# A change to a kernel

A Trainium2 kernel in raw Bass. Each change is traced through the code before it is run; then its result is given, and at the end why.

## The inputs

From the reference program:

~~~python
D_MODEL = 1024
BATCH = 1
SEQ = 128
DEPTH = 2
DEC_BATCH = 1
DEC_SEQ = 512
PAST_LEN = 128
GRID_W = 64
N_HEADS = 8
N_KV = 2
HEAD_DIM = 64
GQA = N_HEADS // N_KV
WINDOW = 128
BLOCK = 128
ATT_SCALE = HEAD_DIM ** -0.5
ROPE_BASE = 10000.0
ROPE_PAIRS = HEAD_DIM // 4
DN_HEADS = 4
DK = 128
DV = 128
DN_CONV = 5
CHUNK = 64
N_DIR = 2
ATT_Q = N_HEADS * HEAD_DIM
ATT_KV = N_KV * HEAD_DIM
DN_QK = DN_HEADS * DK
DN_V = DN_HEADS * DV
DN_CONV_CH = 2 * DN_QK + DN_V
MIX_WIDTH = ATT_Q + DN_V
IN_DIM = ATT_Q + 2 * ATT_KV + DN_CONV_CH + DN_V + 2 * N_DIR * DN_HEADS
SPLIT_POINTS = (ATT_Q, ATT_Q + ATT_KV, ATT_Q + 2 * ATT_KV, ATT_Q + 2 * ATT_KV + DN_CONV_CH,
                ATT_Q + 2 * ATT_KV + DN_CONV_CH + DN_V,
                ATT_Q + 2 * ATT_KV + DN_CONV_CH + DN_V + N_DIR * DN_HEADS)
N_EXPERTS = 16
N_GROUPS = 4
EXPERTS_PER_GROUP = N_EXPERTS // N_GROUPS
TOP_K = 2
D_FF = 512
EPS = 1e-6
kernel_name = "hybrid_swa_gdn_grouped_moe_diffusion_step"
~~~

The reference program's inputs, by name, type and shape:

~~~text
x_prompt: float32 [1, 128, 1024]
x_sample: float32 [1, 512, 1024]
cache_k: float32 [1, 2, 128, 2, 64]
cache_v: float32 [1, 2, 128, 2, 64]
state_dn: float32 [1, 2, 2, 4, 128, 128]
c: float32 [1, 1024]
c_ctx: float32 [1024]
w_ada: float32 [2, 1024, 6144]
b_ada: float32 [2, 6144]
norm_attn: float32 [2, 1024]
norm_ffn: float32 [2, 1024]
w_in: float32 [2, 1024, 2832]
conv_w: float32 [2, 5, 1536]
a_log: float32 [2, 2, 4]
dt_bias: float32 [2, 2, 4]
q_norm: float32 [2, 64]
k_norm: float32 [2, 64]
sink: float32 [2, 8]
o_norm: float32 [2, 128]
w_out: float32 [2, 1024, 1024]
router_w: float32 [1024, 16]
router_bias: float32 [16]
w_gate: float32 [2, 16, 1024, 512]
w_up: float32 [2, 16, 1024, 512]
w_down: float32 [2, 16, 512, 1024]
~~~

## The kernel

This version passes the check below. Parts that the changes do not touch are left out, as marked.

~~~python
from contextlib import ExitStack
import concourse.bass as bass
from concourse import mybir
import math
import numpy as np
ALU = mybir.AluOpType
ACT = mybir.ActivationFunctionType
AX = mybir.AxisListType
F32 = mybir.dt.float32
I32 = mybir.dt.int32
F32R = mybir.dt.float32r
P = 128
D = 1024
KD = D // P
DEPTH = 2
SETUP_LAYERS = (0,)
SEQ, DEC_SEQ, PAST = 128, 512, 128
NT = (SEQ + DEC_SEQ) // P
T = NT * P
GRID_W = 64
NH, NKV, HD = 8, 2, 64
GQA = NH // NKV
NDIR, DH, DK = 2, 4, 128
NCONV = 5
CONV_CH = 3 * DH * DK
CT = CONV_CH // P
ATT_Q, ATT_KV = NH * HD, NKV * HD
DNV = DH * DK
Q0, CONV0 = 0, ATT_Q + 2 * ATT_KV
Z0 = CONV0 + CONV_CH
AB0 = Z0 + DNV
IN_DIM = AB0 + 2 * NDIR * DH
NE, NG, EPG = 16, 4, 4
FF = 512
KF = FF // P
EPS = 1e-6
ATT_SCALE = HD ** -0.5
ROPE_BASE, PAIRS = 10000.0, HD // 4
HB = 64
LEVELS = [2, 4, 8, 16, 32]
BF16 = mybir.dt.bfloat16
PIECES, PIECE = 6, 2048
MAXC = 2 * T // P + NE - 1
ZERO = 256
BIG = 1e30
LINE = 2 + SEQ + 4 + DEC_SEQ + 2
OUTL = LINE - 4
LAT = SEQ + 4
# ... lines 49 to 53 left out
def constants():
# ... lines 55 to 76 left out
    at, cols, out = 0, {}, []
    for name, a in parts.items():
        a = np.asarray(a, np.float32)
        cols[name] = (at, at + a.shape[1])
        at += a.shape[1]
        out.append(a)
    return cols, np.ascontiguousarray(np.concatenate(out, axis=1))
# ... lines 84 to 91 left out
class Phase:
    def __init__(self, nc, ctx, name, l=0):
        self.nc, self.ctx, self.name, self.l, self.sems, self.soft = nc, ctx, name, l, [], []
    def sb(self, name, shape, dt=F32):
        return self.ctx.enter_context(self.nc.sbuf_tensor(f"{self.name}_{name}_{self.l}", shape, dt))
    def sem(self, name):
# ... lines 98 to 110 left out
class Chain:
    def __init__(self, eng, sem):
        self.eng, self.sem, self.n = eng, sem, 0
# ... lines 114 to 121 left out
class Modulation:
    ROUNDS, COLS, STRIP = 3, 2048, 32
    def __init__(self, ph, G, A, l, slots, banks, tag, gains=None, rows=None):
        self.G, self.A, self.l, self.ring, self.slots, self.banks = G, A, l, slots, len(slots), banks
        self.rows = ph.sb(tag + "mod", [P, self.ROUNDS, 512]) if rows is None else rows
        self.bias = ph.sb(tag + "ada_bias", [P, self.ROUNDS, 512])
        self.gains = ph.sb(tag + "gains", [P, 512])[:, :] if gains is None else gains
        self.loaded = [ph.sem(f"{tag}ada_loaded{i}") for i in range(self.slots)]
        self.cleared, self.small_in = ph.sem(tag + "ada_cleared"), ph.sem(tag + "ada_small_in")
        self.item_done, self.row_ready, self.rows_out = (ph.sem(tag + n) for n in ("ada_item", "mod_ready", "mod_out"))
# ... lines 132 to 135 left out
        A, l = self.A, self.l
# ... lines 137 to 150 left out
    def pe_item(self, pe, n):
# ... lines 152 to 156 left out
        for j in range(4):
            at = self.STRIP * j
            mm = pe.matmul(self.G.ps[at:at + self.STRIP, bank, :], self.G.condT[:, k, :], self.ring[slot][:, j * 512:(j + 1) * 512],
                           start=(k == 0), stop=(k == KD - 1))
        mm.then_inc(self.item_done, 1)
# ... lines 162 to 173 left out
    def store(self, eng):
        eng.wait_ge(self.row_ready, self.READY)
        dst = self.A.mod_rows[self.l].rearrange("c (r j n) -> c r j n", j=4, n=512)
        for j in range(4):
            eng.dma_start(dst[:, :, j, :], self.rows[self.STRIP * j:self.STRIP * j + 2, :, :]).then_inc(self.rows_out, 16)
        eng.wait_ge(self.rows_out, 16 * 4)
def setup_phase(nc, A, G, layers):
    with ExitStack() as ctx:
        ph = Phase(nc, ctx, "setup")
# ... lines 183 to 187 left out
        const_in, c_in, x_in = ph.sem("const_in"), ph.sem("c_in"), ph.sem("x_in")
        act_c, pe_c, cond_ready = ph.sem("act_c"), ph.sem("pe_c"), ph.sem("cond_ready")
        NITEM = Modulation.ROUNDS * KD
        blocks = ExitStack()
        block = blocks.enter_context(nc.Block())
        @block.sync
        def _(sp):
# ... lines 195 to 207 left out
        def _(pool):
# ... lines 209 to 211 left out
        def _(act):
# ... lines 213 to 219 left out
        def _(pe):
# ... lines 221 to 228 left out
        def _(dve):
# ... lines 230 to 241 left out
            dve.tensor_copy(G.onesb[:, :], G.c("ones"))
            dve.tensor_copy(G.beforeb[:, :], G.c("before"))
            for d, tri in ((0, "upper"), (1, "lower")):
                dve.tensor_scalar(G.maskb[:, d, :], G.c(tri), 1.0, BIG, ALU.subtract, ALU.mult)
# ... lines 246 to 253 stand in the diff
        self.ss = ph.sb("ss", [P, NT])
        self.lnv = ph.sb("lnv", [P, NT])
        self.rstd = ph.sb("rstd", [P, NT])
        self.mod_in, self.sq, self.lns, self.rs = (ph.sem(n) for n in ("mod_in", "sq_done", "ln_done", "rstd_ready"))
        self.scaled, self.h_ready = ph.sem("h_scaled"), ph.sem("h_ready")
        self.turned, self.act_took, self.dve_took = ph.sem("h_turned"), ph.sem("act_took"), ph.sem("dve_took")
    def load(self, eng):
        base = self.which * 3 * D
        eng.dma_start(self.shift[:, :, :], self.A.mod_rows[self.l][:, base:base + D].partition_broadcast(P)).then_inc(self.mod_in, 16)
        eng.dma_start(self.scale[:, :, :], self.A.mod_rows[self.l][:, base + D:base + 2 * D].partition_broadcast(P)).then_inc(self.mod_in, 16)
    def act_stats(self, act):
        G = self.G
        for t in range(NT):
            if t:
                act.wait_ge(self.sq, t)
            act.activation(self.junk, G.x[:, t, :], ACT.Square, accum_out=self.ss[:, t:t + 1]).then_inc(self.sq, 1)
        act.wait_ge(self.sq, NT)
        act.activation(self.lnv[:, :], self.ss[:, :], ACT.Ln, bias=G.eps[:, :], scale=1.0 / D).then_inc(self.lns, 1)
# ... lines 272 to 280 stand in the diff
            dve.wait_ge(self.rs, 1)
            dve.wait_ge(self.mod_in, 32)
        if t >= self.nrow:
            dve.wait_ge(self.turned, 2 * (t - self.nrow) + 2)
        dve.scalar_tensor_tensor(out=self.rows[:, b, :], in0=G.x[:, t, :], scalar=self.rstd[:, t:t + 1],
                                 in1=self.scale[:, c, :], op0=ALU.mult, op1=ALU.mult).then_inc(self.scaled, 1)
        dve.wait_ge(self.scaled, t + 1)
        dve.tensor_tensor(self.rows[:, b, :], self.rows[:, b, :], self.shift[:, c, :], ALU.add).then_inc(self.h_ready, 1)
        if t:
            self.dve_take(dve, t - 1)
# ... lines 291 to 304 stand in the diff
                tr = pe.transpose(self.G.ps[:, 2 * (t % 2) + half, k * P:(k + 1) * P],
                                  self.rows[:, t % self.nrow, at:at + P], self.G.c("ident"))
            tr.then_inc(self.turned, 1)
def projection_phase(nc, l, A, G, M):
    QKH = NH + NKV
# ... lines 310 to 316 stand in the diff
            at[0] += math.prod(shape)
# ... lines 318 to 325 stand in the diff
        xa, lo, hi, nb, lnb = (ph.sb(n, [P, NT, NDIR * DH]) for n in ("xa", "lo", "hi", "nb", "lnb"))
        shift, scale = flat(ada.shift), flat(ada.scale)
        sq = shift[:, 0:2 * OUTL].rearrange("p (a n) -> p a n", a=2)
# ... lines 329 to 339 stand in the diff
            return G.qkv[:, t, 0:QKH * HD].rearrange("p (h d) -> p h d", d=HD)
        NTURN = 2 * NT + 1
        def take_turn(op, eng, n, sem, **kw):
            eng.wait_ge(s_["turn_p"], n + 1)
            bank = G.ps[:, 4 + n % 4, :]
            if n < NT:
                ins = op(M.qT[:, :, n * P:(n + 1) * P], bank.rearrange("p (k n) -> p k n", k=4), **kw)
            else:
# ... lines 348 to 365 stand in the diff
                        sp.dma_start(gain[:, NH:, :], A.k_norm[l:l + 1, :].unsqueeze(1).to_broadcast([P, NKV, HD])).then_inc(s_["small_in"], 16)
                        sp.dma_start(dtb[:, :], A.dt_bias[l:l + 1].rearrange("a d h -> a (d h)").to_broadcast([P, NDIR * DH])).then_inc(s_["small_in"], 16)
                        sp.dma_start(alog[:, :], A.a_log[l:l + 1].rearrange("a d h -> a (d h)").to_broadcast([P, NDIR * DH])).then_inc(s_["small_in"], 16)
                        sp.dma_start(kctx[:, :], A.cache_k[0, l:l + 1].rearrange("a s k d -> (a s) (k d)")).then_inc(s_["ctx_in"], 16)
                sp.wait_ge(s_["k_rows"], 1)
                sp.dma_start(A.new_k[0, l:l + 1].rearrange("a s k d -> (a s) (k d)"), G.qkv[:, 0, ATT_Q:ATT_Q + ATT_KV]).then_inc(s_["kv_out"], 16)
                sp.dma_start(A.new_v[0, l:l + 1].rearrange("a s k d -> (a s) (k d)"), G.qkv[:, 0, ATT_Q + ATT_KV:]).then_inc(s_["kv_out"], 16)
                sp.wait_ge(s_["kv_out"], 32)
# ... lines 374 to 413 stand in the diff
                pe.wait_ge(s_["ctx_in"], 16)
                for n in range(NTURN):
                    if n >= 4:
                        pe.wait_ge(s_["turn_v" if n % 2 else "turn_a"], (n - 4) // 2 + 1)
                    bank = G.ps[:, 4 + n % 4, :]
                    if n < NT:
                        for k in range(GQA):
                            tr = pe.transpose(bank[:, k * P:(k + 1) * P], G.qkv[:, n, 2 * k * HD:2 * (k + 1) * HD], G.c("ident"))
                    else:
                        u = n - NT
                        tr = pe.transpose(bank[:, 0:P], kctx[:, :] if u == NT else G.qkv[:, u, ATT_Q:ATT_Q + ATT_KV], G.c("ident"))
# ... lines 425 to 431 stand in the diff
                    for ct in range(2 * t, min(2 * t + 2, NQK)):
                        pe.wait_ge(s_["norm_sq_done"], ct + 1)
                        if ct >= 2:
                            pe.wait_ge(s_["norm_ln_done"], 2 * (ct - 1))
                        for at, n, b in segs:
                            mm = pe.matmul(G.ps[:, 2 * (ct % 2) + b, 0:n], G.c("ones"), sq[:, ct % 2, at:at + n],
# ... lines 438 to 444 stand in the diff
                pe.wait_ge(s_["norm_ln_done"], 2 * NQK)
                for which, sem, taken in ((2, "vt_p", "v_taken"), (1, "kt_p", "k_taken")):
                    for t in range(NT):
                        if which == 1 and t == 0:
# ... lines 449 to 451 left out
                        for h in range(DH):
                            tr = pe.transpose(G.ps[:, 2 * (which - 1) + t % 2, h * P:(h + 1) * P],
                                              G.qkvT[:, which * DH + h, tok0(t):tok0(t) + P], G.c("ident"))
                        tr.then_inc(s_[sem], 1)
            @block.scalar
            def _(act):
# ... lines 458 to 468 stand in the diff
                    act.activation(G.qkvT[:, ct, :], cvs[:, ct % RC, :], ACT.Silu).then_inc(s_["silu_done"], 1)
                def square(ct):
                    if ct >= 2:
                        act.wait_ge(s_["ss_p"], ct - 1)
                    act.activation(sq[:, ct % 2, :], G.qkvT[:, ct, :], ACT.Square).then_inc(s_["norm_sq_done"], 1)
                def unit(ct):
                    act.wait_ge(s_["ss_p"], ct + 1)
                    if ct:
                        act.wait_ge(s_["normed"], ct)
                    for at, n, b in segs:
# ... lines 479 to 489 stand in the diff
                    if t >= 2:
                        act.wait_ge(s_["head_ss"], t - 1)
                    act.activation(sqh[:, t % 2, :], G.qkv[:, t, 0:QKH * HD], ACT.Square).then_inc(s_["head_sq"], 1)
                act.wait_ge(s_["head_ss"], NT + 1)
                act.activation(rs[:, :, :], ss[:, :, :], ACT.Ln).then_inc(s_["head_ln"], 1)
                act.wait_ge(s_["head_ln"], 1)
                act.activation(rs[:, :, :], rs[:, :, :], ACT.Exp, scale=-0.5).then_inc(s_["head_rs"], 1)
                act.wait_ge(s_["pads"], 1)
                for ct in range(CT):
# ... lines 499 to 515 stand in the diff
                act.activation(lo[:, :, :], lo[:, :, :], ACT.Exp).then_inc(s_["e1"], 1)
                act.activation(alog[:, :], alog[:, :], ACT.Exp).then_inc(s_["ea"], 1)
                act.activation(nb[:, :, :], G.ab[:, :, NDIR * DH:], ACT.Exp, scale=-1.0).then_inc(s_["nbexp"], 1)
                act.wait_ge(s_["e1"], 1)
                act.activation(lo[:, :, :], lo[:, :, :], ACT.Ln, bias=1.0).then_inc(s_["l1"], 1)
# ... lines 521 to 527 stand in the diff
                        unit(ct)
                act.wait_ge(s_["gc_read"], 1)
                act.activation(M.ecum[:, :, :, :], M.cum[:, :, :, :], ACT.Exp).then_inc(s_["exps"], 1)
                act.activation(M.dec[:, :, :, :], M.dec[:, :, :, :], ACT.Exp).then_inc(s_["exps"], 1)
                act.activation(M.gtot[:, :, :, :], M.gtot[:, :, :, :], ACT.Exp).then_inc(s_["exps"], 1)
                for t in range(NT):
                    act.wait_ge(s_["vt_p"], t + 1)
                    act.activation(M.vrow[:, t, :], G.ps[:, 2 + t % 2, :], ACT.Copy).then_inc(s_["v_taken"], 1)
            @block.vector
            def _(dve):
                ch = Chain(dve, s_["chain"])
                def conv(ct):
                    dve.wait_ge(s_["chan_taken"], 2 * (ct + 1))
                    if ct >= RC:
                        dve.wait_ge(s_["silu_done"], ct - RC + 1)
                    for i in range(NCONV):
                        w = cwT[:, i * CT + ct:i * CT + ct + 1]
                        src, out = raw[:, ct % RC, i:i + OUTL], cvs[:, ct % RC, :]
                        if i:
                            dve.wait_ge(s_["conv_step"], ct * (NCONV - 1) + i)
                            ins = dve.scalar_tensor_tensor(out=out, in0=src, scalar=w, in1=out, op0=ALU.mult, op1=ALU.add)
                        else:
                            ins = dve.tensor_scalar(out, src, w, None, ALU.mult)
                        ins.then_inc(s_["conv_done" if i == NCONV - 1 else "conv_step"], 1)
                def head_sums():
                    for t in range(NT):
                        dve.wait_ge(s_["head_sq"], t + 1)
                        dve.tensor_reduce(ss[:, t, :], sqh[:, t % 2, :].rearrange("p (h d) -> p h d", d=HD), AX.X, ALU.add)\
                           .then_inc(s_["head_ss"], 1)
                    dve.wait_ge(s_["head_ss"], NT)
                    dve.tensor_scalar(ss[:, :, :], ss[:, :, :], 1.0 / HD, EPS, ALU.mult, ALU.add).then_inc(s_["head_ss"], 1)
                def head_rows(t):
                    if t == 0:
                        dve.wait_ge(s_["head_rs"], 1)
# ... lines 562 to 564 left out
                    if t == 0:
                        ins.then_inc(s_["k_rows"], 1)
                        dve.wait_ge(s_["k_rows"], 1)
                        dve.tensor_copy(ss[:, 0, 0:1], rs[:, 0, 0:1]).then_inc(s_["prepped"], 1)
# ... lines 569 to 571 left out
                    for ax in range(2):
                        x0, x1 = hv[:, :, ax, 0, :], hv[:, :, ax, 1, :]
                        c0 = (t - 1) * 2 * PAIRS + ax * PAIRS
                        cos, sin = (row(G.c(n)[:, c0:c0 + PAIRS], QKH) for n in ("cos", "sin"))
# ... lines 576 to 579 left out
                        dve.tensor_tensor(x0, rt[:, 0], rt[:, 1], ALU.subtract)
                        ins = dve.tensor_tensor(x1, rt[:, 2], rt[:, 3], ALU.add)
                        if ax:
                            ins.then_inc(s_["prepped"], 1)
                            dve.wait_ge(s_["prepped"], t + 1)
                        else:
                            ch.link(ins)
                def normalize(ct):
                    dve.wait_ge(s_["rn_done"], ct + 1)
# ... lines 589 to 594 stand in the diff
                dve.wait_ge(s_["cw_ready"], 1)
                for ct in range(CT):
                    conv(ct)
                    if 1 <= ct <= NT:
# ... lines 599 to 605 stand in the diff
                ch.link(dve.tensor_scalar(lo[:, :, :], xa[:, :, :], 0.0, None, ALU.min))
                dve.tensor_tensor(lo[:, :, :], lo[:, :, :], hi[:, :, :], ALU.subtract).then_inc(s_["x_ready"], 1)
                dve.wait_ge(s_["l1"], 1)
                dve.wait_ge(s_["ea"], 1)
                ch.link(dve.tensor_tensor(hi[:, :, :], hi[:, :, :], lo[:, :, :], ALU.add))
                ch.link(dve.tensor_tensor(hi[:, :, :], hi[:, :, :], row(alog[:, :], NT), ALU.mult))
# ... lines 612 to 614 left out
                for d in range(NDIR):
                    ch.link(dve.tensor_copy(M.beta[:, d, :, :], nb[:, :, d * DH:(d + 1) * DH]))
                    ins = dve.tensor_scalar(M.g[:, d, :, :], hi[:, :, d * DH:(d + 1) * DH], -1.0, None, ALU.mult)
# ... lines 618 to 626 left out
                dve.tensor_tensor(M.dec[:, :, :, :], M.gtot[:, :, :, :], M.cum[:, :, :, :], ALU.subtract).then_inc(s_["gc_read"], 1)
                for d in range(NDIR):
# ... lines 629 to 636 left out
def mixer_phase(nc, l, A, G, M):
# ... lines 638 to 641 left out
    with ExitStack() as ctx:
        ph = Phase(nc, ctx, "mixer", l)
        at_u = [0]
        def carve(*shape):
            at_u[0] += math.prod(shape)
            return G.carve(at_u[0] - math.prod(shape), shape)
        E, QK, YF, z, u2, w, oz, Sg = (carve(2, DH, P) for _ in range(8))
        S, pr, pT = carve(2, NDIR, DH, P), carve(NKV, 512), carve(NKV, 512)
# ... lines 650 to 663 left out
        s_ = {n: ph.sem(n) for n in names}
# ... lines 665 to 678 left out
        flat = lambda a: a.rearrange("p h n -> p (h n)")
        half = lambda b: slice(HB * b, HB * (b + 1))
        bank = lambda b: G.ps[:, b, :].rearrange("p (h n) -> p h n", h=DH)
        blocks = lambda b, c=0: G.ps[:, b, 256 * c:256 * (c + 1)].rearrange("p (h n) -> p h n", h=DH)
        with nc.Block() as block:
            @block.sync
            def _(sp):
# ... lines 686 to 688 left out
                if l == 0:
                    dst = A.y_table.rearrange("(p c) n -> p (c n)", p=P).rearrange("p (m n) -> p m n", n=ZERO)
                    sp.dma_start(dst, G.zero[:, :].unsqueeze(1).to_broadcast([P, MAXC * D // ZERO, ZERO])).then_inc(G.y_zero, 16)
# ... lines 692 to 696 left out
            def _(pool):
# ... lines 698 to 728 left out
            def _(pe):
                def scores(n):
# ... lines 731 to 734 left out
                    for kv in range(NKV):
                        mm = pe.matmul(G.ps[:, 4 + kv, 0:k], q(kv), M.kT[half(kv), own[0] * P:own[0] * P + k],
                                       start=True, stop=(t == 0))
                    if t:
                        for kv in range(NKV):
                            mm = pe.matmul(G.ps[:, 4 + kv, k:k + P], q(kv), M.kT[half(kv), T:T + PAST], start=False,
                                           stop=(run[0] == t and t == NT - 1))
                        masks = [(m, x) for m, x in ((0, t - 1), (1, t + 1)) if x in own]
                        for kv in range(NKV):
                            for m, x in masks:
                                a = run.index(x) * P
                                mm = pe.matmul(G.ps[:, 4 + kv, a:a + P], G.eyeb[:, :], G.maskb[:, m, :], start=False,
# ... lines 747 to 757 left out
                def values(n):
# ... lines 759 to 762 left out
                    for i, x in enumerate(run):
                        for kv in range(NKV):
                            v = (vctx[:, half(kv)] if x == NT else
                                 G.qkv[:, x, ATT_Q + ATT_KV + kv * HD:ATT_Q + ATT_KV + (kv + 1) * HD])
                            mm = pe.matmul(G.ps[half(kv), 6, 0:P], v, pT[:, kv, i * P:(i + 1) * P],
# ... lines 768 to 773 left out
                def four(b, lhsT, rhs, sem):
                    for h in range(DH):
                        mm = pe.matmul(G.ps[:, b, h * P:(h + 1) * P], lhsT(h), rhs(h), start=True, stop=True)
                    mm.then_inc(s_[sem], 1)
                def eight(b, c, lhsT, rhs, sem):
                    for h in range(DH):
                        for r in range(2):
                            mm = pe.matmul(G.ps[half(r), b, 256 * c + h * HB:256 * c + (h + 1) * HB],
                                           lhsT(h)[half(r)], rhs(h)[half(r)], start=True, stop=True)
                    mm.then_inc(s_[sem], 1)
                for s in range(NT):
# ... lines 785 to 829 left out
                    for h in range(DH):
                        for d in range(2):
                            mm = pe.matmul(G.ps[half(1 - d), 2, h * HB:(h + 1) * HB], BtL[half(d), h, :],
# ... lines 833 to 842 left out
                    for h in range(DH):
                        for d in range(2):
                            mm = pe.matmul(G.ps[half(d), 3, h * HB:(h + 1) * HB], T1L[half(1 - d), h, :],
# ... lines 846 to 867 left out
            def _(act):
# ... lines 869 to 919 left out
            def _(dve):
# ... lines 921 to 1021 left out
def tail_phase(nc, l, A, G, M, R):
    with ExitStack() as ctx:
        ph = Phase(nc, ctx, "tail", l)
        KA = ATT_Q // P
        NR = 2 * NT
        BM, BL, BO, NOB, BN, BX = 0, 1, 2, 3, 5, 6
        wo, gate, tmp, gain = (G.carve(a, s) for a, s in ((0, (KD, D)), (KD * D, (2, D)), ((KD + 2) * D, (2, 512)), ((KD + 3) * D, (DK,))))
        rows = M.kv[:, 0:3 * D].rearrange("p (b n) -> p b n", n=D)
        sqb = M.kv[:, 0:NT * DNV].rearrange("p (t n) -> p t n", n=DNV)
        mT, hT = G.qkvT[:, 0:DH, 0:T], G.qkvT[:, DH:DH + KD, 0:T]
        def pool_of(buffer):
            flat, at = buffer, [0]
# ... lines 1034 to 1048 left out
        junk, gains, warm = of_qkv(512), of_qkv(512), ph.sb("warm", [P, 2])
# ... lines 1050 to 1072 left out
        s_ = {n: ph.sem(n) for n in names}
        with nc.Block() as block:
            @block.sync
            def _(sp):
# ... lines 1077 to 1081 left out
                for which in range(2):
                    src = A.mod_rows[l][:, (3 + which) * D:(4 + which) * D].rearrange("c (k p) -> c k p", p=P)
# ... lines 1084 to 1102 left out
            def _(pool):
# ... lines 1104 to 1112 left out
            def _(pe):
# ... lines 1114 to 1136 left out
                def logits(t, h):
                    pe.wait_ge(s_["x_took"], 2 * t + h + 1)
                    out = G.ps[:, BM, 0:NE] if t == NT - 1 else G.ps[:, BL, t * NE:(t + 1) * NE]
                    for k in range(4 * h, 4 * h + 4):
                        mm = pe.matmul(out, hT[:, k, t * P:(t + 1) * P], rwc[:, int(t > 0), k, :], start=(k == 0), stop=(k == KD - 1))
# ... lines 1142 to 1155 left out
                for c in range(2):
                    for k in range(KD):
                        mm = pe.matmul(G.ps[:, BL, c * NE:(c + 1) * NE], mcol[:, c * KD + k:c * KD + k + 1].to_broadcast([P, P]),
# ... lines 1159 to 1183 left out
                for t in range(NT):
                    mm = pe.matmul(G.ps[0:NE, BX + 1, 0:1], sel[:, t, :], G.onesb[:, 0:1], start=(t == 0), stop=(t == NT - 1))
                mm.then_inc(s_["cnt_p"], 1)
                for t in range(NT):
                    for u in range(t + 1):
                        mm = pe.matmul(G.ps[:, BX, t * NE:(t + 1) * NE], (G.onesb if u < t else G.beforeb)[:, :], sel[:, u, :],
# ... lines 1190 to 1197 left out
                for i in range(2 * NT):
                    mm = pe.matmul(G.ps[:, BO, 0:2 * MAXC], onep[:, i, :], tokc[:, i].rearrange("p a c -> p (a c)"),
# ... lines 1200 to 1202 left out
            def _(act):
# ... lines 1204 to 1255 left out
            def _(dve):
# ... lines 1257 to 1392 left out
def expert_phase(nc, l, A, G, R):
    with ExitStack() as ctx:
        ph = Phase(nc, ctx, "expert", l)
        raw = R.raw
        w_hi = ph.sb("w_hi", [P, PIECES, PIECE], F32R)
        w_lo = ph.sb("w_lo", [P, PIECES, PIECE], F32R)
        xg = ph.sb("xg", [P, D])
        x_hi, x_lo = (ph.sb(n, [P, KD * P], F32R) for n in ("x_hi", "x_lo"))
        h_hi, h_lo = (ph.sb(n, [P, KF * P], F32R) for n in ("hid_hi", "hid_lo"))
# ... lines 1402 to 1411 left out
        turned = G.ps[:, 2:4, :].rearrange("p b n -> p (b n)")
# ... lines 1413 to 1424 left out
        with nc.Block() as block:
            @block.sync
            def _(sp):
# ... lines 1428 to 1432 left out
            def _(pool):
# ... lines 1434 to 1447 left out
            def _(pe):
# ... lines 1449 to 1464 left out
                def chunk(e, k, last, final):
                    pe.wait_ge(x_lo_done, k + 1)
                    pe.wait_ge(hid_done, k + 1)
                    for n, done in ((0, g_p), (1, u_p)):
                        for q in range(KD):
# ... lines 1470 to 1473 left out
                            mm = product(G.ps[:, n, :], x_hi[:, at], x_lo[:, at], j, q % 4 * FF, q == 0, q == KD - 1)
# ... lines 1475 to 1486 left out
                    for q in range(KF):
# ... lines 1488 to 1491 left out
                        for h in range(2):
                            mm = product(G.ps[:, 5 + h, :], h_hi[:, at], h_lo[:, at], j, q % 2 * D + h * 512, q == 0, q == KF - 1)
# ... lines 1494 to 1499 left out
            def _(act):
# ... lines 1501 to 1513 left out
                def chunk(e, k, last, final):
# ... lines 1515 to 1541 left out
                    dst = A.y_table.rearrange("(c p) n -> c p n", p=P)[bass.ds(k, 1)].rearrange("a p n -> p (a n)")
# ... lines 1543 to 1548 left out
            def _(dve):
# ... lines 1550 to 1552 left out
                def split(e, j):
                    dve.wait_ge(w_hi_done, e * PIECES + (j + 1))
                    dve.tensor_tensor(w_lo[:, j, :], raw[:, j, :], w_hi[:, j, :].bitcast(F32), ALU.subtract).then_inc(w_lo_done, 1)
# ... lines 1556 to 1561 left out
                def chunk(e, k, last, final):
# ... lines 1563 to 1571 left out
                    dve.tensor_tensor(h_lo[:, :], G.ps[:, 4, :], h_hi[:, :].bitcast(F32), ALU.subtract).then_inc(h_lo_done, 1)
# ... lines 1573 to 1582 left out
def combine_phase(nc, l, A, G, R):
    with ExitStack() as ctx:
        ph = Phase(nc, ctx, "combine", l)
# ... lines 1586 to 1589 left out
        gate_in, first, both, gated, added = (ph.sem(n) for n in ("gate_in", "first", "both", "gated", "added"))
        with nc.Block() as block:
            @block.sync
            def _(sp):
                sp.dma_start(gate[:, :, :], A.mod_rows[l][:, 5 * D:6 * D].partition_broadcast(P)).then_inc(gate_in, 16)
            @block.gpsimd
            def _(pool):
# ... lines 1597 to 1606 left out
            def _(act):
                for t in range(NT):
                    act.wait_ge(got[t % NBUF], 32 * (t // NBUF + 1))
                    act.activation(yy[:, t % NBUF, 0, :], yy[:, t % NBUF, 0, :], ACT.Copy, scale=R.gates[:, 0, t:t + 1]).then_inc(first, 1)
            @block.vector
            def _(dve):
# ... lines 1613 to 1623 left out
def store_phase(nc, A, G):
    with ExitStack() as ctx:
        out = ctx.enter_context(nc.semaphore("x_out"))
        with nc.Block() as block:
            @block.sync
            def _(sp):
# ... lines 1630 to 1634 left out
def build(nc, A, const_cols, n_const, layers=DEPTH):
    with ExitStack() as top:
        def sb(name, shape, dt=F32, ctx=top):
            return ctx.enter_context(nc.sbuf_tensor(name, shape, dt))
        G = Names()
        G.ps = top.enter_context(nc.psum_tensor("ps", [P, 8, 512], F32))
        G.const = sb("consts_sb", [P, n_const])
        G.c = lambda name: G.const[:, const_cols[name][0]:const_cols[name][1]]
        G.x = sb("x_sb", [P, NT, D])
        G.eps, G.lnq = sb("eps", [P, 1]), sb("lnq", [P, 1])
# ... lines 1645 to 1650 stand in the diff
            view = G.raw[:, at:at + math.prod(shape)]
            if len(shape) == 1:
                return view
            return view.rearrange(f"p ({' '.join(names)}) -> p {' '.join(names)}", **dict(zip(names, shape)))
        G.carve = carve
        G.y_zero = top.enter_context(nc.semaphore("y_zero"))
        G.condT = sb("condT", [P, KD, Modulation.STRIP])
        G.const_cols = const_cols
        G.soft = {n: top.enter_context(nc.semaphore(n)) for n in
                  ("gathered", "y_got0", "y_got1", "y_got2")}
        A.mod_rows = [nc.dram_tensor(f"mod_rows{l}", [2, 6 * D], F32, kind="Internal").ap() for l in range(layers)]
        A.h_table = nc.dram_tensor("h_table", [T, D], F32, kind="Internal").ap()
        A.y_table = nc.dram_tensor("y_table", [MAXC * P, D], F32, kind="Internal").ap()
        setup_phase(nc, A, G, SETUP_LAYERS)
        for l in range(layers):
            with ExitStack() as moe:
                R = Names()
                R.slots = sb(f"slots_{l}", [P, 2, NT], I32, ctx=moe)
                R.gates = sb(f"gates_{l}", [P, 2, NT], ctx=moe)
                R.chunks = sb(f"chunks_{l}", [P, NE], I32, ctx=moe)
                R.base = sb(f"chunk_base_{l}", [P, NE + 1], I32, ctx=moe)
                R.last = sb(f"last_chunk_{l}", [P, NE], I32, ctx=moe)
# ... lines 1673 to 1685 stand in the diff
                    M.kT = sb(f"kT_{l}", [P, T + PAST], ctx=mixer)
                    projection_phase(nc, l, A, G, M)
                    M.aT = sb(f"attT_{l}", [P, GQA, T], ctx=mixer)
                    M.o = sb(f"o_{l}", [P, NT, DNV], ctx=mixer)
# ... lines 1690 to 1697 left out
_OUTS = [("y_prompt", (1, SEQ, D)), ("y_sample", (1, DEC_SEQ, D)), ("new_k", (1, DEPTH, SEQ, NKV, HD)),
         ("new_v", (1, DEPTH, SEQ, NKV, HD)), ("new_state", (1, DEPTH, NDIR, DH, DK, DK))]
def kernel(**inputs):
# ... lines 1701 to 1703 left out
    cols, consts = constants()
    arrays, args = {}, {}
    for name in _INS:
        a = np.ascontiguousarray(inputs[name])
        arrays["in_" + name] = a
        args[name] = nc.dram_tensor("in_" + name, a.shape, mybir.dt.from_np(a.dtype), kind="ExternalInput").ap()
    arrays["in_consts"] = consts
    args["consts"] = nc.dram_tensor("in_consts", consts.shape, F32, kind="ExternalInput").ap()
    for name, shape in _OUTS:
        args[name] = nc.dram_tensor("out_" + name, shape, F32, kind="ExternalOutput").ap()
    A = Names()
    (A.x_prompt, A.x_sample, A.cache_k, A.cache_v, A.state_dn, A.c, A.c_ctx, A.w_ada, A.b_ada, A.norm_attn, A.norm_ffn,
     A.w_in, A.conv_w, A.a_log, A.dt_bias, A.q_norm, A.k_norm, A.sink, A.o_norm, A.w_out, A.router_w, A.router_bias,
     A.w_gate, A.w_up, A.w_down) = [args[name] for name in _INS]
    A.consts = args["consts"]
    A.y_prompt, A.y_sample, A.new_k, A.new_v, A.new_state = [args[name] for name, _ in _OUTS]
    build(nc, A, cols, consts.shape[1])
    r = run_bass_kernel_spmd(nc, [arrays], core_ids=[0])
    return tuple(r.results[0]["out_" + name] for name, _ in _OUTS)
~~~

## The check

Each version is built for the chip and then run in the instruction-level simulator with its race detector on. The run must end, and the outputs must be finite and agree with the reference within bounds. A version can fail by a data race, a semaphore race, a deadlock, NaN or inf, wrong values, a read of memory that it has not written, or a refusal by the build. The simulator fills memory that was never written with NaN and refuses most reads of bytes that still belong to an earlier tile.

## Change 1, to the kernel above

~~~diff
--- before.py
+++ after.py
@@ -246,8 +246,8 @@
         blocks.close()
         ph.close()
 class Adaln:
-    def __init__(self, ph, G, A, l, which, hT, rows, junk):
-        self.ph, self.G, self.A, self.l, self.which, self.hT = ph, G, A, l, which, hT
+    def __init__(self, ph, G, A, l, which, hi_of, lo_of, rows, junk):
+        self.ph, self.G, self.A, self.l, self.which, self.hi_of, self.lo_of = ph, G, A, l, which, hi_of, lo_of
         self.shift = ph.sb("shift", [P, 2, D])
         self.scale = ph.sb("scale", [P, 2, D])
         self.rows, self.nrow, self.junk = rows, rows.shape[1], junk
@@ -272,9 +272,11 @@
         act.wait_ge(self.lns, 1)
         act.activation(self.rstd[:, :], self.lnv[:, :], ACT.Exp, scale=-0.5).then_inc(self.rs, 1)
     def act_take(self, act, t):
-        act.wait_ge(self.turned, 2 * t + 1)
-        act.activation(self.hT[:, 0:4, t * P:(t + 1) * P], self.G.ps[:, 2 * (t % 2), :].rearrange("p (k n) -> p k n", k=4),
-                       ACT.Copy).then_inc(self.act_took, 1)
+        for half in range(2):
+            act.wait_ge(self.turned, 2 * t + half + 1)
+            act.activation(self.hi_of(t, half), self.turned_half(t, half), ACT.Copy).then_inc(self.act_took, 1)
+    def turned_half(self, t, half):
+        return self.G.ps[:, 2 * (t % 2) + half, :].rearrange("p (k n) -> p k n", k=4)
     def dve_tile(self, dve, t):
         G, c, b = self.G, int(t > 0), t % self.nrow
         if t == 0:
@@ -291,14 +293,14 @@
         if t == NT - 1:
             self.dve_take(dve, t)
     def dve_take(self, dve, t):
-        dve.wait_ge(self.turned, 2 * t + 2)
-        dve.tensor_copy(self.hT[:, 4:8, t * P:(t + 1) * P],
-                        self.G.ps[:, 2 * (t % 2) + 1, :].rearrange("p (k n) -> p k n", k=4)).then_inc(self.dve_took, 1)
+        for half in range(2):
+            dve.wait_ge(self.act_took, 2 * t + half + 1)
+            dve.tensor_tensor(self.lo_of(t, half), self.turned_half(t, half), self.hi_of(t, half).bitcast(F32),
+                              ALU.subtract).then_inc(self.dve_took, 1)
     def pe_tile(self, pe, t):
         pe.wait_ge(self.h_ready, t + 1)
         if t >= 2:
-            pe.wait_ge(self.act_took, t - 1)
-            pe.wait_ge(self.dve_took, t - 1)
+            pe.wait_ge(self.dve_took, 2 * (t - 1))
         for half in range(2):
             for k in range(4):
                 at = (4 * half + k) * P
@@ -310,7 +312,16 @@
     NQK = 2 * DH
     with ExitStack() as ctx:
         ph = Phase(nc, ctx, "projection", l)
-        hT = ph.sb("hT", [P, KD, T])
+        h_hi = ph.sb("hT_hi", [P, KD, T], F32R)
+        KH = KD // 2
+        flat = lambda a: a[:, :, :].rearrange("p a b -> p (a b)")
+        lo_halves = [a.rearrange("p (t k n) -> p t k n", t=NT, k=KH) for a in (flat(G.z_r), M.kv_r[:, 0:NT * DNV])]
+        def lo_of(t, half):
+            return lo_halves[half][:, t, :, :]
+        def hi_of(t, half):
+            return h_hi[:, KH * half:KH * (half + 1), t * P:(t + 1) * P]
+        def h_low(k, a, b):
+            return lo_halves[k // KH][:, a:b, k % KH, :]
         RS, RC = 2, 2
         at = [0]
         def carve(*shape):
@@ -318,8 +329,8 @@
             return G.carve(at[0] - math.prod(shape), shape)
         ring, raw, cvs, gain = carve(RS, KD, 512), carve(RC, LINE), carve(RC, OUTL), carve(QKH, HD)
         kctx, cwr = carve(ATT_KV), carve(P)[0:NCONV * CT, :]
-        flat = lambda a: a[:, :, :].rearrange("p a b -> p (a b)")
-        ada = Adaln(ph, G, A, l, 0, hT, flat(G.z)[:, 0:2 * D].rearrange("p (a n) -> p a n", a=2), flat(cvs)[:, 0:D])
+        spare = M.kv[:, NT * DNV:2 * NT * DNV]
+        ada = Adaln(ph, G, A, l, 0, hi_of, lo_of, spare[:, 0:2 * D].rearrange("p (a n) -> p a n", a=2), flat(cvs)[:, 0:D])
         cwT = ph.sb("cwT", [P, NCONV * CT])
         ss, rs = ph.sb("qk_ss", [P, NT, QKH]), ph.sb("qk_rs", [P, NT, QKH])
         dtb, alog = ph.sb("dt_bias", [P, NDIR * DH]), ph.sb("a_log", [P, NDIR * DH])
@@ -329,11 +340,14 @@
         sqh = shift[:, 0:2 * QKH * HD].rearrange("p (a n) -> p a n", a=2)
         rn = scale[:, 0:OUTL]
         rt = scale[:, OUTL:OUTL + 4 * QKH * PAIRS].rearrange("p (a h n) -> p a h n", a=4, h=QKH)
-        QG, KVG, C0G, ABG, ZG = 0, 1, 2, 5, 6
-        groups = [(Q0, 512), (ATT_Q, 256)] + [(CONV0 + 512 * n, 512) for n in range(3)] + [(AB0, 16), (Z0, 512)]
+        QG, KVG, C0G, ZG = 0, 1, 2, 5
+        NAB = 2 * NDIR * DH
+        groups = [[(Q0, 512)], [(ATT_Q, 2 * ATT_KV), (AB0, NAB)]] + [[(CONV0 + 512 * n, 512)] for n in range(3)] + [[(Z0, 512)]]
+        width = [sum(n for _, n in g) for g in groups]
+        landed = [16 * sum(len(groups[o]) for o in range(g % RS, g + 1, RS)) for g in range(len(groups))]
         loaded = [ph.sem(f"in_loaded{i}") for i in range(RS)]
         names = ("cw_in small_in ctx_in cw_turned cw_ready pads chan chan_taken conv_step conv_done silu_done rowp row_taken "
-                 "chain head_sq head_ss head_ln head_rs k_rows prepped kv_out turn_p turn_a turn_v norm_sq_done ss_p norm_ln_done "
+                 "w_hi w_lo q_lo chain head_sq head_ss head_ln head_rs k_rows prepped kv_out turn_p turn_a turn_v norm_sq_done ss_p norm_ln_done "
                  "rn_done normed x_ready e1 l1 ea nbexp lnb g_ready gc_p gc_read exps kt_p vt_p k_taken v_taken").split()
         s_ = {n: ph.sem(n) for n in names}
         def heads_of(t):
@@ -348,18 +362,45 @@
                 ins = op(M.kT[:, (n - NT) * P:(n - NT + 1) * P], bank[:, 0:P], **kw)
             ins.then_inc(s_[sem], 1)
         segs = [(0, SEQ, 1), (LAT, DEC_SEQ, 0)]
+        BC = 136
+        hold = G.qkvT_r[:, :, :].rearrange("p c n -> p (c n)")
+        q_hi = hold[:, 0:KD * 512].rearrange("p (k n) -> p k n", k=KD)
+        kv_hi = hold[:, KD * 512:KD * (512 + 2 * BC)].rearrange("p (k n) -> p k n", k=KD)
+        c_hi = M.kv_r[:, NT * DNV:NT * DNV + 2 * KD * P].rearrange("p (a k n) -> p a k n", a=2, k=KD)
+        ring_r = G.raw_r[:, 0:RS * KD * 512].rearrange("p (s k n) -> p s k n", s=RS, k=KD)
+        def high_of(g):
+            return {QG: q_hi, KVG: kv_hi, ZG: ring_r[:, 0]}[g]
+        blocks = [(QG, slice(P * b, P * (b + 1))) for b in range(4)] + [(KVG, slice(BC * b, BC * (b + 1))) for b in range(2)]
+        QB, KVB = 4, 2
+        CB0, ZB0 = len(blocks), len(blocks) + CT
+        blocks += [(C0G + ct // 4, slice(ct % 4 * P, (ct % 4 + 1) * P)) for ct in range(CT)]
+        blocks += [(ZG, slice(P * b, P * (b + 1))) for b in range(4)]
+        def raw_block(n, of=ring):
+            g, cols = blocks[n]
+            return of[:, g % RS, :, cols]
+        def high_block(n):
+            g, cols = blocks[n]
+            return c_hi[:, (n - CB0) % 2] if CB0 <= n < ZB0 else high_of(g)[:, :, cols]
+        def low_block(eng, n, sem):
+            eng.wait_ge(s_["w_hi"], n + 1)
+            eng.tensor_tensor(raw_block(n, ring_r), raw_block(n), high_block(n).bitcast(F32), ALU.subtract).then_inc(s_[sem], 1)
+        by_dve = (2, 3)
+        lows = [n for n in range(len(blocks)) if n not in by_dve]
         with nc.Block() as block:
             @block.sync
             def _(sp):
                 src = A.w_in[l:l + 1].rearrange("a (k p) n -> p (a k) n", p=P)
                 ada.load(sp)
-                for g, (c0, n) in enumerate(groups):
+                for g, slices in enumerate(groups):
                     if g >= RS:
                         if g - RS < C0G:
                             sp.wait_ge(s_["rowp"], NT * (g - RS + 1))
-                        elif g - RS < ABG:
+                        else:
                             sp.wait_ge(s_["chan"], 4 * (g - RS - C0G + 1))
-                    sp.dma_start(ring[:, g % RS, :, 0:n], src[:, :, c0:c0 + n]).then_inc(loaded[g % RS], 16)
+                    at = 0
+                    for c0, n in slices:
+                        sp.dma_start(ring[:, g % RS, :, at:at + n], src[:, :, c0:c0 + n]).then_inc(loaded[g % RS], 16)
+                        at += n
                     if g == 1:
                         sp.dma_start(cwr[:, :], A.conv_w[l:l + 1].rearrange("a i (c p) -> (a i c) p", p=P)).then_inc(s_["cw_in"], 16)
                         sp.dma_start(gain[:, 0:NH, :], A.q_norm[l:l + 1, :].unsqueeze(1).to_broadcast([P, NH, HD])).then_inc(s_["small_in"], 16)
@@ -374,40 +415,51 @@
             @block.gpsimd
             def _(pool):
                 pool.memset(raw[:, :, :], 0.0).then_inc(s_["pads"], 1)
+                for n in lows:
+                    low_block(pool, n, "w_lo")
             @block.tensor
             def _(pe):
                 def rows(g, tiles):
-                    r0 = {QG: 0, KVG: NT, ABG: 2 * NT, ZG: 3 * NT}[g]
+                    r0 = {QG: 0, KVG: NT, ZG: 2 * NT}[g]
                     for t in tiles:
                         r = r0 + t
                         if t == 0:
-                            pe.wait_ge(loaded[g % RS], 16 * (g // RS + 1))
+                            pe.wait_ge(s_["w_lo"], lows.index({QG: 1, KVG: CB0 - 1, ZG: len(blocks) - 1}[g]) + 1)
+                            pe.wait_ge(s_["q_lo"], len(by_dve))
                         if r >= 4:
                             pe.wait_ge(s_["row_taken"], r - 3)
+                        out, n = G.ps[:, 4 + r % 4, 0:width[g]], width[g]
                         for k in range(KD):
-                            mm = pe.matmul(G.ps[:, 4 + r % 4, 0:groups[g][1]], hT[:, k, t * P:(t + 1) * P],
-                                           ring[:, g % RS, k, 0:groups[g][1]], start=(k == 0), stop=(k == KD - 1))
+                            hi, lo = h_hi[:, k, t * P:(t + 1) * P], h_low(k, t, t + 1)[:, 0, :]
+                            w_hi, w_lo = high_of(g)[:, k, 0:n], ring_r[:, g % RS, k, 0:n]
+                            pe.matmul(out, hi, w_hi, start=(k == 0), stop=False)
+                            pe.matmul(out, hi, w_lo, start=False, stop=False)
+                            mm = pe.matmul(out, lo, w_hi, start=False, stop=(k == KD - 1))
                         mm.then_inc(s_["rowp"], 1)
+                ada.pe_tile(pe, 0)
                 for t in range(NT):
-                    ada.pe_tile(pe, t)
-                pe.wait_ge(ada.act_took, NT)
-                pe.wait_ge(ada.dve_took, NT)
-                rows(QG, range(NT))
+                    if t + 1 < NT:
+                        ada.pe_tile(pe, t + 1)
+                    pe.wait_ge(ada.dve_took, 2 * (t + 1))
+                    rows(QG, [t])
                 rows(KVG, range(NT))
                 pe.wait_ge(s_["cw_in"], 16)
                 pe.wait_ge(s_["row_taken"], 2 * NT)
                 pe.transpose(G.ps[:, 7, 0:NCONV * CT], cwr[:, :], G.c("ident")[0:NCONV * CT, 0:NCONV * CT]).then_inc(s_["cw_turned"], 1)
                 for ct in range(CT):
                     g = C0G + ct // 4
-                    if ct % 4 == 0:
-                        pe.wait_ge(loaded[g % RS], 16 * (g // RS + 1))
+                    pe.wait_ge(s_["w_lo"], lows.index(CB0 + ct) + 1)
                     if ct >= 2:
                         pe.wait_ge(s_["chan_taken"], 2 * (ct - 1))
-                    w = lambda k: ring[:, g % RS, k, (ct % 4) * P:(ct % 4 + 1) * P]
+                    w_hi, w_lo = high_block(CB0 + ct), raw_block(CB0 + ct, ring_r)
+                    outs = [(G.ps[:, 2 * (ct % 2) + b, 0:(until - t) * P], t, until) for b, t, until in ((0, 0, 2), (1, 2, NT))]
                     for k in range(KD):
-                        pe.matmul(G.ps[:, 2 * (ct % 2), :], w(k), hT[:, k, P:T], start=(k == 0), stop=(k == KD - 1))
-                    for k in range(KD):
-                        mm = pe.matmul(G.ps[:, 2 * (ct % 2) + 1, 0:P], w(k), hT[:, k, 0:P], start=(k == 0), stop=(k == KD - 1))
+                        for out, t, until in outs:
+                            pe.matmul(out, w_hi[:, k, :], h_hi[:, k, t * P:until * P], start=(k == 0), stop=False)
+                        for out, t, until in outs:
+                            pe.matmul(out, w_hi[:, k, :], h_low(k, t, until), start=False, stop=False)
+                        for out, t, until in outs:
+                            mm = pe.matmul(out, w_lo[:, k, :], h_hi[:, k, t * P:until * P], start=False, stop=(k == KD - 1))
                     mm.then_inc(s_["chan"], 1)
                 pe.wait_ge(s_["cw_ready"], 1)
                 pe.wait_ge(s_["prepped"], NT)
@@ -425,7 +477,6 @@
                     tr.then_inc(s_["turn_p"], 1)
                 pe.wait_ge(s_["turn_a"], (NTURN + 1) // 2)
                 pe.wait_ge(s_["turn_v"], NTURN // 2)
-                rows(ABG, range(NT))
                 pe.wait_ge(s_["chan_taken"], 2 * CT)
                 for t in range(NT):
                     rows(ZG, [t])
@@ -438,7 +489,7 @@
                                            start=True, stop=True)
                         mm.then_inc(s_["ss_p"], 1)
                 pe.wait_ge(s_["g_ready"], 1)
-                pe.wait_ge(s_["row_taken"], 4 * NT)
+                pe.wait_ge(s_["row_taken"], 3 * NT)
                 for d, tri in ((0, "upper"), (1, "lower")):
                     pe.matmul(G.ps[:, 4, d * 20:(d + 1) * 20], G.c(tri), M.g[:, d, :, :], start=True, stop=True)
                 pe.matmul(G.ps[:, 5, 0:40], G.c("ones"), M.g[:, :, :, :], start=True, stop=True).then_inc(s_["gc_p"], 1)
@@ -458,11 +509,13 @@
                 def take_row(r):
                     g, t = r // NT, r % NT
                     act.wait_ge(s_["rowp"], r + 1)
-                    dst = [G.qkv[:, t, 0:ATT_Q], G.qkv[:, t, ATT_Q:], G.ab[:, t, :], G.z[:, t, :]][g]
+                    dst = [G.qkv[:, t, 0:ATT_Q], G.qkv[:, t, ATT_Q:], G.z[:, t, :]][g]
                     src = G.ps[:, 4 + r % 4, 0:dst.shape[1]]
                     if g == 0:
                         dst = dst.rearrange("p (j g d) -> p g j d", g=NKV, j=GQA)
                         src = src.rearrange("p (g j d) -> p g j d", g=NKV, j=GQA)
+                    if g == 1:
+                        act.activation(G.ab[:, t, :], G.ps[:, 4 + r % 4, 2 * ATT_KV:2 * ATT_KV + NAB], ACT.Copy)
                     act.activation(dst, src, ACT.Copy).then_inc(s_["row_taken"], 1)
                 def silu(ct):
                     act.wait_ge(s_["conv_done"], ct + 1)
@@ -479,11 +532,29 @@
                         act.activation(rn[:, at:at + n], G.ps[:, 2 * (ct % 2) + b, 0:n], ACT.Ln, bias=G.eps[:, :]).then_inc(s_["norm_ln_done"], 1)
                     act.wait_ge(s_["norm_ln_done"], 2 * ct + 2)
                     act.activation(rn, rn, ACT.Exp, scale=-0.5, bias=G.lnq[:, :] if ct < DH else 0.0).then_inc(s_["rn_done"], 1)
+                def high(n):
+                    g = blocks[n][0]
+                    act.wait_ge(loaded[g % RS], landed[g])
+                    if CB0 + 2 <= n < ZB0:
+                        act.wait_ge(s_["chan"], n - CB0 - 1)
+                    elif n >= ZB0:
+                        act.wait_ge(s_["chan"], CT - 4 + (n - ZB0) + 1)
+                    act.activation(high_block(n), raw_block(n), ACT.Copy).then_inc(s_["w_hi"], 1)
                 ada.act_stats(act)
+                ada.act_take(act, 0)
+                for n in range(QB):
+                    high(n)
                 for t in range(NT):
-                    ada.act_take(act, t)
-                for r in range(2 * NT):
+                    if t + 1 < NT:
+                        ada.act_take(act, t + 1)
+                    if t == 2:
+                        for n in range(QB, QB + KVB):
+                            high(n)
+                    take_row(t)
+                for r in range(NT, 2 * NT):
                     take_row(r)
+                    if r >= 2 * NT - 2:
+                        high(CB0 + r - (2 * NT - 2))
                 act.wait_ge(s_["row_taken"], 2 * NT)
                 act.wait_ge(ada.h_ready, NT)
                 for t in range(NT):
@@ -499,17 +570,20 @@
                     act.wait_ge(s_["chan"], ct + 1)
                     if ct >= RC:
                         act.wait_ge(s_["conv_done"], ct - RC + 1)
-                    act.activation(raw[:, ct % RC, 2 + LAT:2 + LAT + DEC_SEQ], G.ps[:, 2 * (ct % 2), :], ACT.Copy)\
+                    b = 2 * (ct % 2)
+                    act.activation(raw[:, ct % RC, 2:2 + SEQ], G.ps[:, b, 0:P], ACT.Copy)
+                    act.activation(raw[:, ct % RC, 2 + LAT:2 + LAT + P], G.ps[:, b, P:2 * P], ACT.Copy).then_inc(s_["chan_taken"], 1)
+                    act.activation(raw[:, ct % RC, 2 + LAT + P:2 + LAT + DEC_SEQ], G.ps[:, b + 1, 0:(NT - 2) * P], ACT.Copy)\
                        .then_inc(s_["chan_taken"], 1)
-                    act.activation(raw[:, ct % RC, 2:2 + SEQ], G.ps[:, 2 * (ct % 2) + 1, 0:P], ACT.Copy)\
-                       .then_inc(s_["chan_taken"], 1)
+                    if ct + 2 < CT:
+                        high(CB0 + ct + 2)
+                    if ct >= CT - 4:
+                        high(ZB0 + ct - (CT - 4))
                     if ct:
                         silu(ct - 1)
                 for n in range(0, NTURN, 2):
                     take_turn(act.activation, act, n, "turn_a", func=ACT.Copy)
                 silu(CT - 1)
-                for r in range(2 * NT, 3 * NT):
-                    take_row(r)
                 act.wait_ge(s_["silu_done"], CT)
                 square(0)
                 act.wait_ge(s_["x_ready"], 1)
@@ -521,7 +595,7 @@
                 act.wait_ge(s_["nbexp"], 1)
                 act.activation(lnb[:, :, :], nb[:, :, :], ACT.Ln, bias=1.0).then_inc(s_["lnb"], 1)
                 for t in range(NT):
-                    take_row(3 * NT + t)
+                    take_row(2 * NT + t)
                     for ct in range(2 * t, min(2 * t + 2, NQK)):
                         if ct + 1 < NQK:
                             square(ct + 1)
@@ -589,6 +663,9 @@
                     dve.tensor_tensor(G.qkvT[:, ct, :], G.qkvT[:, ct, :], rn, ALU.mult).then_inc(s_["normed"], 1)
                 for t in range(NT):
                     ada.dve_tile(dve, t)
+                    if t == 0:
+                        for n in by_dve:
+                            low_block(dve, n, "q_lo")
                 head_sums()
                 dve.wait_ge(s_["cw_turned"], 1)
                 dve.tensor_copy(cwT[:, :], G.ps[:, 7, 0:NCONV * CT]).then_inc(s_["cw_ready"], 1)
@@ -599,7 +676,7 @@
                         head_rows(ct - 1)
                 for n in range(1, NTURN, 2):
                     take_turn(dve.tensor_copy, dve, n, "turn_v")
-                dve.wait_ge(s_["row_taken"], 3 * NT)
+                dve.wait_ge(s_["row_taken"], 2 * NT)
                 ch.link(dve.memset(rn, 0.0))
                 ch.link(dve.tensor_tensor(xa[:, :, :], G.ab[:, :, 0:NDIR * DH], row(dtb[:, :], NT), ALU.add))
                 ch.link(dve.tensor_scalar(hi[:, :, :], xa[:, :, :], 0.0, None, ALU.max))
@@ -1645,6 +1722,10 @@
         G.zero = sb("zero", [P, ZERO])
         G.eyeb, G.maskb = sb("eye_bf", [P, P], BF16), sb("mask_bf", [P, 2, P], BF16)
         G.onesb, G.beforeb = sb("ones_bf", [P, P], BF16), sb("before_bf", [P, P], BF16)
+        def rounded(name, shape):
+            with nc.sbuf_tensor(name, shape, F32R) as t:
+                return t
+        G.raw_r = rounded("shared_r", [P, PIECES * PIECE])
         G.raw = sb("shared", [P, PIECES * PIECE])
         def carve(at, shape):
             names = "abcd"[:len(shape)]
@@ -1673,13 +1754,16 @@
                 R.idx = sb(f"slot_tokens_{l}", [P, MAXC], I32, ctx=moe)
                 R.raw = G.carve(0, (PIECES, PIECE))
                 with ExitStack() as mixer:
+                    G.qkvT_r = rounded(f"qkvT_r{l}", [P, CT, OUTL])
                     G.qkvT = sb(f"qkvT_{l}", [P, CT, OUTL], ctx=mixer)
                     G.qkv = sb(f"qkv_{l}", [P, NT, ATT_Q + 2 * ATT_KV], ctx=mixer)
+                    G.z_r = rounded(f"z_r{l}", [P, NT, DNV])
                     G.z = sb(f"z_{l}", [P, NT, DNV], ctx=mixer)
                     G.ab = sb(f"ab_{l}", [P, NT, 2 * NDIR * DH], ctx=mixer)
                     M = Names()
                     M.g, M.beta, M.cum, M.gtot, M.dec, M.ecum, M.bias = (
                         sb(f"dn_{n}_{l}", [P, NDIR, NT, DH], ctx=mixer) for n in ("g", "beta", "cum", "gtot", "dec", "ecum", "bias"))
+                    M.kv_r = rounded(f"kvrows_r{l}", [P, 2 * NT * DNV])
                     M.kv = sb(f"kvrows_{l}", [P, 2 * NT * DNV], ctx=mixer)
                     M.krow, M.vrow = (M.kv[:, a * NT * DNV:(a + 1) * NT * DNV].rearrange("p (t n) -> p t n", n=DNV) for a in range(2))
                     M.qT = sb(f"qT_{l}", [P, GQA, T], ctx=mixer)
~~~

### Trace

**Step 1. Inventory, in the diff's order.**
- `Adaln.__init__`: `hT` becomes `hi_of` and `lo_of`.
- `act_take`: two ACT copies per tile into `hi_of`; `act_took` now counts 2 per tile.
- `dve_take`: subtracts `hi` from the PSUM half into `lo_of`; `dve_took` counts 2 per tile. `pe_tile` waits on it alone.
- `projection_phase`: `h_hi` is F32R; the lo halves lie in `z_r` and `kv_r[0:2560]`; the adaln rows move to `M.kv[2560:]`.
- `groups`: AB is merged into KV (width 272); six groups; `landed` gives load counts; new semaphores `w_hi`, `w_lo`, `q_lo`.
- `q_hi`, `kv_hi` in `qkvT_r`; `c_hi` in `kv_r[2560:4608]`; `ring_r` aliases the ring; 22 blocks; `low_block`.
- SP: loads per slice. Pool: low blocks in order of `lows`. PE: three products per k, new banks split, AB rows removed. ACT: `high`, reordered rows, three channel copies. DVE: blocks 2 and 3, and the wait falls to `2 * NT`.
- `build`: `rounded` makes F32R names over later F32 buffers.

**Step 2. Space and aliases.** `ring_r` spans 8192 of 12288 words. `q_hi` plus `kv_hi` is 4096 + 2176 = 6272 of 12·644 = 7728. `c_hi` ends at 4608 of 5120. `h_hi` has the size of the old `hT`. `rounded` leaves its `with` and the next line allocates the same word count, so the alias rests on the allocator giving the freed address back; lines printed do not show the allocator, and nothing printed contradicts it.

**Step 3. Adaln hand-over.** Does the PE overwrite banks too soon? For t=2 `pe.wait_ge(self.dve_took, 2 * (t - 1))` is 2, both halves of tile 0; each DVE subtraction itself waited on `act_took`. For t=4 it is 6, tiles 0 to 2. Both readers of banks 0 to 3 are covered. ACT and DVE on one bank are ordered by `act_took`.

Start-up cycle: ACT takes tile 0, then runs `high(0..3)`. DVE after tile 0 waits for `w_hi` 4 and then goes to tile 1. The PE needs `h_ready` 2 for its tile 1, which follows. No engine waits on a later step of another.

**Step 4. Loads.** `landed` is 16, 32, 32, 48, 48, 64 for g=0..5: slot 0 gets 16, 32, 48; slot 1 gets 32, 48, 64. Each is the total for all loads of that slot so far. Slot reuse: g=2 waits `rowp` 5, g=3 `rowp` 10, g=4 `chan` 4, g=5 `chan` 8. The PE had waited on `w_lo`, and on `q_lo` for DVE's blocks 2 and 3, before those products, so the in-place subtractions were over too.

**Step 5. Other reuse of bytes.** Adaln rows share bytes with `c_hi`. The first `high(CB0)` runs after `take_row(8)`, whose `rowp` 9 follows every transpose on the PE; the Trainium skill's TensorE page says matmuls complete in program order. `G.z[:, t, :]` covers exactly tile t's low half 0, and it is written after `rowp` for the ZG row of tile t, the last reader. `silu(0)` over `q_hi` comes after all QG and KVG rows. These hold.

The removed AB rows take `row_taken` from 4·NT to 3·NT; the PE wait and DVE's `2 * NT` match. The `ab` copy has no increment of its own, but ACT is strict FIFO and the following copy carries it.

**Step 6. The counting of `w_hi`.** `low_block` does `eng.wait_ge(s_["w_hi"], n + 1)`. That is right only if ACT runs `high(n)` in order of n. Is that so?

Constants: QB=4, KVB=2, so CB0=6; CT=12, so ZB0=18; 22 blocks.
- Start: `high(0..3)`, then at t=2 `high(4)`, `high(5)`; count 6.
- r=8 and r=9: `high(6)`, `high(7)`; count 8.
- ct=0: `high(CB0 + 2)` = `high(8)`; count 9. ct=1: `high(9)`; count 10. Middle, ct=5: `high(13)`; count 14. ct=7: `high(15)`; count 16.
- ct=8: `if ct + 2 < CT` is 10 < 12, so `high(16)`; count 17. Next `if ct >= CT - 4` is 8 >= 8, so `high(ZB0 + 0)` = `high(18)`; count 18.
- ct=9: 11 < 12, so `high(17)`; count 19. Then `high(19)`; count 20.
- ct=10: `high(20)`; ct=11: `high(21)`; count 22.

So the order is 16, 18, 17, 19. Block 18 overtakes block 17.

**Step 7. What Pool does at block 17.** `lows` keeps index order, so Pool goes 16, 17, 18. For n=17 it waits for `w_hi` 18. That value is reached by `high(18)` at ct=8, not by `high(17)`. Does anything else hold Pool back? The body is only that wait and the subtraction. Does anything hold ACT's `high(17)` until Pool is done? Its waits are `loaded`, `chan` n−CB0−1 = 10, and, before it in ct=9, `chan` 10 and `conv_done` 8. `chan` 10 comes from the PE at ct=9, which waited for `w_lo` of block 15 only. No edge runs either way.

The shared bytes: block 17 has g=4, ring slot 0, columns 384:512. Pool writes them in place through `ring_r`, while `high(17)` reads them through `raw_block`. `high_block(17)` is `c_hi[:, 1]`, since 11 % 2 = 1: Pool reads it and ACT writes it, unordered. At that time `c_hi[:, 1]` still holds block 15's weights, so the subtraction would also use the wrong high part: finite, and wrong.

Is it a semaphore race instead? All `w_hi` increments come from ACT in FIFO order, so the wait is met by one definite increment; it is just the wrong one. The conflict is on data.

**Step 8. Remaining places.** Pool's n=18 waits for 19, which arrives with `high(17)`; `high(18)` is earlier, so it is safe. n=19 to 21 agree. The counts for DVE's blocks 2 and 3 agree. The PE waits `lows.index(n) + 1` give 2 for QG, 4 for KVG, 20 for ZG, all reachable, so no deadlock. Pool operands are all SBUF, so the bar on PSUM does not bite. The F32R operands are written by ACT, DVE or Pool into F32R names; a builder objection is not shown by any printed line.

**Step 9. Weighing.** The certain fault is the `w_hi` order at blocks 17 and 18. Pool's subtraction for 17 and ACT's `high(17)` are unordered on ring slot 0 and on `c_hi[:, 1]`, whichever comes first in time. Wrong values would follow from the same place, but the detector should see the conflict first. The lesser risk is a builder refusal over the F32R aliases. The forecast is a data race.

Verdict before the run: it fails with a data race (chance of passing: 4 in 100).

### Result

The version failed with a data race.

~~~text
RaceCondition: Single-core race (core 0)
READ(shared) without proper synchronization with prior op WRITE(shared_r) which is Pool instruction #24, but this READ is only synchronized with Pool instructions through #22.
Prior Instruction I-367 :  PL TensorTensor wait:S[projection_w_hi_0]>=18 out=[dt.float32r@shared_r_set+384:[[12288, 128], [512, 8], [1, 128]]] in=[dt.float32@shared_set+384:[[12288, 128], [512, 8], [1, 128]], dt.float32@kvrows_r0_set+3584:[[5120, 128], [1, 1024]]] op=AluOpType.subtract  update:S[projection_w_lo_0]++1
Current Instruction I-1718 : ACT Activation wait:S[projection_chan_0]>=10 out=[dt.float32r@kvrows_r0_set+3584:[[5120, 128], [1, 1024]]] in=[dt.float32@shared_set+384:[[12288, 128], [512, 8], [1, 128]], 0, 1, 0] func=ActivationFunctionType.Copy  update:S[projection_w_hi_0]++1
~~~

## Trying a fix

Steps 6 and 7 found this: Pool's prior write in `shared_r` at +384 is `low_block` 17 after `projection_w_hi_0` >= 18, and ACT's current read, waiting for `projection_chan_0` >= 10, is `high(17)`. The repair must make `high` run in block order, as `n + 1` assumes.

~~~diff
--- before.py
+++ after.py
@@ -578,6 +578,7 @@
                     if ct + 2 < CT:
                         high(CB0 + ct + 2)
-                    if ct >= CT - 4:
-                        high(ZB0 + ct - (CT - 4))
+                    if ct == CT - 1:
+                        for n in range(ZB0, len(blocks)):
+                            high(n)
                     if ct:
                         silu(ct - 1)
~~~

`high(17)` now runs at ct=9 as the eighteenth increment, and blocks 18 to 21 follow at ct=11, so every `n + 1` names its own copy. Their waits, `chan` 9 to 12 and `loaded[1]` 64, are reachable there, and the PE needs these blocks only for ZG rows. No count or space changes. What remains is a fault hidden behind the first race, such as an F32R alias or a later reuse of bytes; the traced orders speak for a pass. Chance of passing: 88 in 100.

The patched version passed the check.

The pass confirms that issuing blocks 18 to 21 after `high(17)` closes the race, and the check found no second fault behind it; the patched version was not run on a chip. It is a cure: every `n + 1` now names its own block. It moves `high(18)` to `high(20)` from the trips ct=8 to ct=10 into the trip ct=11. Block order was not the only repair, although the try says "must": `low_block` could instead have waited for each block's place in ACT's order, 19 for block 17 and 18 for block 18.

## Why change 1 failed

A count on a shared semaphore proves only how many increments have come, so a wait for `n + 1` covers block n only if `high(n)` is among ACT's first n + 1 calls. Issuing in index order guarantees this; `high(17)` was the nineteenth call, and Pool waited for 18. Before the change nothing rewrote the ring in place: the PE waited for `loaded` and read it. A chip run would likely be harmed (not run): the Trainium skill's overview calls unsynchronised access by independent engines a real hazard.

The trace in hindsight. Step 6 decided it, by walking ACT's order through the last trips; Step 7 carried it to the reported bytes. Both hold.

Step 2 rested on the allocator, which is not printed; the message treats `shared_r` and `shared` as the same memory, settling that pair. The doubt about a builder refusal of F32R names is settled by a program that built and ran. Step 7's wrong values were not observed, since the race ended the run first. Step 8 did not check that `high_of` puts ZG's high part in slot 0, over blocks 14 to 17. The waits of `high(18)` to `high(21)` for `chan` 9 to 12 close that, and the patched version keeps them.

To carry over. Where a consumer waits for a shared counter to reach `n + 1`, list the producer's calls in issue order through every conditional of the last trips, and check that each block n's increment is among the first n + 1. A block that comes earlier, as block 18 did, is covered; one that comes later is not.
